# A change to a kernel

A Trainium2 kernel in raw Bass. Each change is traced through the code before it is run; then its result is given, and at the end why.

## The inputs

From the reference program:

~~~python
D_MODEL = 1024
BATCH = 1
SEQ = 1024
DEPTH = 1
DEC_BATCH = 8
DEC_SEQ = 8
PAST_LEN = 1024
PAGE_SIZE = 128
D_ATTN = D_MODEL // 2
D_SSM = D_MODEL - D_ATTN
H_A = 4
DV = D_ATTN // H_A
DQK = DV // 2
Q_BLOCK = 128
SSM_CH = 16
SSM_GROUPS = D_SSM // SSM_CH
SSM_P = 64
PEER_HEADS = 8
PEER_KEYS = 128
PEER_EXPERTS = PEER_KEYS * PEER_KEYS
PEER_TOPK = 16
PEER_DKEY = 256
PEER_DHALF = PEER_DKEY // 2
PEER_BLOCK = 128
ALPHA = (2.0 * DEPTH) ** 0.25
BETA = (8.0 * DEPTH) ** -0.25
EPS = 1e-5
MASK_VALUE = -1e30
kernel_name = "hymba_diffattn_s5_peer_step"
~~~

The reference program's inputs, by name, type and shape:

~~~text
x_prompt: float32 [1, 1024, 1024]
x_sample: float32 [8, 8, 1024]
cache_k: float32 [1, 80, 128, 4, 2, 64]
cache_v: float32 [1, 80, 128, 4, 128]
state_ssm_re: float32 [1, 8, 32, 64]
state_ssm_im: float32 [1, 8, 32, 64]
page_table: int32 [8, 8]
w_in: float32 [1, 1024, 2048]
lambda_q1: float32 [1, 64]
lambda_k1: float32 [1, 64]
lambda_q2: float32 [1, 64]
lambda_k2: float32 [1, 64]
attn_subln_g: float32 [1, 128]
ssm_lambda_re: float32 [1, 32, 64]
ssm_lambda_im: float32 [1, 32, 64]
ssm_log_dt: float32 [1, 32]
ssm_b_re: float32 [1, 32, 64, 16]
ssm_b_im: float32 [1, 32, 64, 16]
ssm_c_re: float32 [1, 32, 16, 64]
ssm_c_im: float32 [1, 32, 16, 64]
ssm_d: float32 [1, 32, 16]
ssm_w_glu: float32 [1, 512, 512]
ssm_b_glu: float32 [1, 512]
w_out: float32 [1, 1024, 1024]
ln1_g: float32 [1, 1024]
ln1_b: float32 [1, 1024]
peer_w_q: float32 [1, 1024, 2048]
peer_q_g: float32 [1, 256]
peer_sub_keys: float32 [1, 8, 2, 128, 128]
peer_u: float32 [1, 16384, 1024]
peer_v: float32 [1, 16384, 1024]
ln2_g: float32 [1, 1024]
ln2_b: float32 [1, 1024]
~~~

## The kernel

This version passes the check below. Parts that the changes do not touch are left out, as marked.

~~~python
import math
from contextlib import ExitStack
import numpy as np
import concourse.bass as bass
from concourse import mybir
from concourse.alu_op_type import AluOpType as ALU
F32 = mybir.dt.float32
I32 = mybir.dt.int32
U32 = mybir.dt.uint32
ACT = mybir.ActivationFunctionType
X = mybir.AxisListType.X
P = 128
DM = 1024
KC = DM // P
SEQ = 1024
NT = SEQ // P
DB, DS = 8, 8
SR = DB * DS
TR = SEQ + SR
DA = 512
H = 4
DQ = 64
DV = 128
G, C, SP_ = 32, 16, 64
GP = G // 2
L = 8
NCH = SEQ // L
NC = NCH + DB
PAST = 1024
PG = 8
EH = 8
TOP = 16
NK = EH * TOP
NKEY = 128
EPS = 1e-5
ALPHA = 2.0 ** 0.25
LAM_INIT = 0.8 - 0.6 * math.exp(0.0)
SLOPE = [2.0 ** (-8.0 * (h + 1) / H) for h in range(H)]
QSCALE = [DQ ** -0.5 / s for s in SLOPE]
MASKED = -1e34
LOW = -3.0e38
WB = SEQ - P
RING = 6
# ... lines 44 to 46 left out
MAGIC = 12582912.0
class Steps:
    def __init__(self, eng, sem):
        self.eng, self.sem, self.n = eng, sem, 0
    def __call__(self, ins):
        self.n += 1
        ins.then_inc(self.sem, 1)
        self.eng.wait_ge(self.sem, self.n)
    def restart(self):
        self.eng.sem_clear(self.sem)
        self.n = 0
def build(nc, a, o):
    top = ExitStack()
    with top:
        def alloc(ctx):
            def sb(name, shape, dt=F32):
                return ctx.enter_context(nc.sbuf_tensor(name, shape, dt))
            return sb
        sems = {}
        def sem(name):
            if name not in sems:
                sems[name] = top.enter_context(nc.semaphore(name))
            return sems[name]
        sb = alloc(top)
        ident = sb("ident", [P, P])
# ... lines 72 to 74 left out
        psum = top.enter_context(nc.psum_tensor("psum", [P, 8, 512], F32))
        bank = [psum[:, i, :] for i in range(8)]
        scr_q = nc.dram_tensor("scr_q", (P, H, TR), F32, kind="Internal").ap()
        scr_s = nc.dram_tensor("scr_s", (P, H, TR), F32, kind="Internal").ap()
        scr_u = nc.dram_tensor("scr_u", (G, C, L, NC), F32, kind="Internal").ap()
        scr_y = nc.dram_tensor("scr_y", (G, C, L, NC), F32, kind="Internal").ap()
        startup(nc, a, o, alloc, sem, ident, kT, vrows, neglam, bank, scr_q, scr_u, scr_y, scr_s)
        trunk(nc, a, o, alloc, sem, ident, kT, vrows, neglam, bank, psum, scr_q, scr_s)
def startup(nc, a, o, alloc, sem, ident, kT, vrows, neglam, bank, scr_q, scr_u, scr_y, scr_s):
    with ExitStack() as ctx:
# ... lines 85 to 100 left out
        BB = sb("BB", [P, 2, GP, C])
        bigA = sb("bigA", [P, G * P])
        bigB = sb("bigB", [P, 2 * GP * NC])
        CP = sb("CP", [P, 2, GP, L + 1, C])
        EX = sb("EX", [P, 2, GP, NCH])
# ... lines 106 to 108 left out
        BP = bigA[:, :].rearrange("p (n i j c) -> p n i j c", n=2, i=GP, j=L)
        T = bigA[:, :].rearrange("p (g c) -> p g c", g=G)
        W = bigB[:, 0:2 * GP * P].rearrange("p (i n c) -> p i n c", i=GP, n=2)
        HP = bigB[:, :].rearrange("p (n i c) -> p n i c", n=2, i=GP)
        K0 = tAB[0:C, :, :].rearrange("c a b -> c (a b)").rearrange("c (g m d) -> c g m d", g=G, m=L)
        V = kT[:, :, :].rearrange("p h t -> p (h t)").rearrange("p (n i c) -> p n i c", n=2, i=GP)
        U = vrows[:, :, :].rearrange("p t n -> p (t n)")[:, 0:G * NC].rearrange("p (g n) -> p g n", g=G)
# ... lines 116 to 125 left out
        CHUNK = [(0, 384), (384, 384), (768, TR - 768)]
        BLOCKS = [6, 7, 0, 1, 2, 3, 4, 5]
        U0, Q0, K_0, G0, V_0 = 0, 12, 24, 42, 62
        def rows_of(t):
            return P if t < NT else SR
        def glu_block(b):
            return (32 * b, 32) if b < 4 else (NCH, DB)
        def w_slot(i):
            return w[:, i % 3, :, :], f"w_in{i % 3}", 16 * (i // 3 + 1)
        with nc.Block() as block:
            @block.sync
            def _(sp):
                def w_load(i):
                    if i >= 3:
                        sp.wait_ge(sem("w_done"), i - 2)
                    sp.dma_start(w[:, i % 3, :, :], a["w_in"][BLOCKS[i]]).then_inc(sem(f"w_in{i % 3}"), 16)
                def x_load(c):
                    t0, n = CHUNK[c]
                    sp.dma_start(xT[:, :, t0:t0 + n], a["x_T"][:, :, t0:t0 + n]).then_inc(sem(f"xT_in{c}"), 16)
                def k_out(n):
                    blk, t = divmod(n, NT + 1)
                    rows = rows_of(t)
                    dst = k_rows[t * P:t * P + P, :] if t < NT else ks_rows
                    sp.wait_ge(sem("k_row"), n + 1)
                    sp.dma_start(dst[:, 256 * blk:256 * blk + 256], krow[:rows, n % 3, :]).then_inc(sem(f"k_out{n % 3}"), 16)
                def v_out(n):
                    blk, t = divmod(n, NT + 1)
                    rows = rows_of(t)
                    dst = v_rows[t * P:t * P + P, :] if t < NT else vs_rows
                    sp.wait_ge(sem("v_row"), n + 1)
                    sp.dma_start(dst[:, 256 * blk:256 * blk + 256], vrows[:rows, t, 256 * blk:256 * blk + 256])\
                      .then_inc(sem("v_out"), 16)
# ... lines 158 to 225 left out
            @block.gpsimd
            def _(pool):
                pool.memset(ident[:, :], 0.0).then_inc(sem("id0"), 1)
                pool.wait_ge(sem("id0"), 1)
                pool.affine_select(out=ident[:, :], in_=ident[:, :], compare_op=ALU.not_equal, fill=1.0,
                                   base=0, pattern=[[-1, P]], channel_multiplier=1).then_inc(sem("ident"), 1)
                pool.wait_ge(sem("ss_Wps"), 8)
                pool.memset(T, 0.0).then_inc(sem("T_zero"), 1)
            @block.tensor
            def _(pe):
                def ring(n):
                    if n >= 4:
                        pe.wait_ge(sem("z_ev"), n - 3)
                    return bank[n % 4]
                def columns(n, i, q, c):
                    slot, name, value = w_slot(i)
                    t0, cols = CHUNK[c]
                    pe.wait_ge(sem(name), value)
                    pe.wait_ge(sem(f"xT_in{c}"), 16)
                    out = ring(n)
                    for k in range(KC):
                        last = pe.matmul(out[:, 0:cols], slot[:, k, P * (q % 2):P * (q % 2) + P], xT[:, k, t0:t0 + cols],
                                         start=k == 0, stop=k == KC - 1)
                    last.then_inc(sem("z_ps"), 1)
                def rows(n, i, t):
                    slot, name, value = w_slot(i)
                    pe.wait_ge(sem(name), value)
                    r = rows_of(t)
                    out = ring(n)
                    for k in range(KC):
                        last = pe.matmul(out[:r, 0:256], xT[:, k, t * P:t * P + r], slot[:, k, :], start=k == 0, stop=k == KC - 1)
                    last.then_inc(sem("z_ps"), 1)
                def k_columns(n):
                    r = rows_of(n % (NT + 1))
                    pe.wait_ge(sem("k_row"), n + 1)
                    if n < 2:
                        pe.wait_ge(sem("ss_y"), GP // 3 + 1)
                    else:
                        pe.wait_ge(sem("k_Tcopied"), n - 1)
                    for c in range(2):
                        last = pe.transpose(bank[4 + n % 2][:, c * P:c * P + r], krow[:r, n % 3, c * P:(c + 1) * P], ident[:r, :r])
                    last.then_inc(sem("k_T"), 1)
# ... lines 268 to 353 left out
            def _(act):
# ... lines 355 to 368 left out
                def evict(n, u, scale):
# ... lines 370 to 374 left out
                    if u < 12:
                        ins = act.activation(st[:, u % 3, 0:cols].rearrange("p (j n) -> p j n", j=L),
                                             bank[n % 4][:, 0:cols].rearrange("p (n j) -> p j n", j=L), ACT.Copy)
                    else:
                        ins = act.activation(st[:, u % 3, 0:cols], bank[n % 4][:, 0:cols], ACT.Copy, scale=scale)
                    ins.then_inc(sem("z_ev"), 1)
# ... lines 381 to 431 left out
            def _(dve):
                step = Steps(dve, sem("dve_step"))
                tt, ts = dve.tensor_tensor, dve.tensor_scalar
                def cmul(ore, oim, ar, ai, br, bi, shape, neg_im=False):
# ... lines 436 to 445 left out
                    if neg_im:
                        step(tt(t1, t1, t2, ALU.add))
                        step(ts(oim, t1, -1.0, None, ALU.mult))
                    else:
                        step(tt(oim, t1, t2, ALU.add))
                dve.wait_ge(sem("lam_in"), 16)
# ... lines 452 to 587 left out
                u2 = B[:, 1, :, :].rearrange("p i c -> p (i c)")[:, 0:P].rearrange("p (b i) -> p b i", b=DB)
                for q, (x0, x1, op) in enumerate(((h0r, h0i, ALU.subtract), (h0i, h0r, ALU.add))):
                    tt(u1, x0, p8[0], ALU.mult)
                    step(tt(u2, x1, p8[1], ALU.mult))
                    step(tt(u1, u1, u2, op))
                    step(tt(tB[:, q * P:(q + 1) * P].rearrange("p (b i) -> p b i", b=DB), u1,
# ... lines 594 to 615 left out
                       .then_inc(sem("gl_mul"), 1)
def trunk(nc, a, o, alloc, sem, ident, kT, vrows, neglam, bank, psum, scr_q, scr_s):
    with ExitStack() as ctx:
        sb = alloc(ctx)
        w_out = sb("w_out_sb", [P, KC, DM])
        keysT = sb("keysT", [P, 2 * EH, NKEY])
        wq = sb("wq", [P, 2, KC, 2 * NKEY])
        lng = sb("lng", [P, 4, DM])
        subg = sb("subg", [P, DV])
        gk = sb("gk", [P, 2])
        bias = sb("bias", [P, SEQ + DS])
        qT = sb("qT", [P, H, P])
        oT = qT
        sT = sb("sT_t", [P, 4, P])
        E = sb("E", [P, 2 * SEQ])
        aT = sb("aT", [P, KC, P])
        x1 = sb("x1", [P, 2, DM])
        junk = sb("junk", [P, DM], mybir.dt.bfloat16)
        UV = sb("UV", [P, RING, 2 * DM])
        D = sb("D", [P, RING, SR])
        id2 = sb("id2", [P, SR])
        small = sb("small", [P, 64])
        bn = sb("bn", [P, 2, 6])
        mv = sb("mv", [P, 2])
        bn2 = sb("bn2", [P, 2, 6])
        mv2 = sb("mv2", [P, 2])
        qh = sb("qh", [P, 2 * NKEY])
        qTh = sb("qTh", [P, 2, P])
        sc = sb("sc", [P, 2, 2 * NKEY])
        sc2 = sb("sc2", [P, 2 * NKEY])
        cand = sb("cand", [P, TOP * TOP])
        vt = sb("vt", [P, 2 * EH, TOP])
        it = sb("it", [P, 2 * EH, TOP], U32)
        itf = sb("itf", [P, 2 * EH, TOP])
        best = sb("best", [P, EH, TOP])
        pos = sb("pos", [P, EH, TOP], U32)
        pf = sb("pf", [P, NK])
        key = sb("key", [P, NK])
        gcur = sb("gcur", [P, 2, NK])
        icur = sb("icur", [P, 2, NK], U32)
        iot_i = sc2[:, 0:TOP].bitcast(I32)
        iot = sb("iot", [P, TOP])
        acts = sb("acts", [P, RING])
        ge = sb("ge", [P, RING])
        wge = sb("wge", [P, RING])
        qbd = sb("qbd", [P, H, 64])
        vnew = sc[0:DS, :, :].rearrange("p a b -> p (a b)")
        PTn = sb("PTn", [DS, 64])
        sel = sb("sel", [64, P])
        rowc = sb("rowc", [64, 8])
        headm = sb("headm", [64, H])
        wm = sb("wm", [64, DS])
        rowi = sb("rowi", [64, 2], I32)
        pages = sb("pages", [1, DB * PG], I32)
        Kst = wq[:, :, :, :].rearrange("p s k n -> p s (k n)").rearrange("p s (g n) -> p s g n", n=DA)
        Ef = E[:, :]
        def S2(c, nk):
            return psum[:, 2 * c:2 * c + 2, :].rearrange("p b n -> p (b n)")[:, 0:nk]
        y_prompt = o[0].rearrange("b t d -> (b t) d")
        y_sample = o[1].rearrange("b t d -> (b t) d")
        ku = a["cache_k"].rearrange("d g t h c q -> (d g) t (h c q)")
        vu = a["cache_v"].rearrange("d g t h v -> (d g) t (h v)")
        table = a["peer_uv"]
        def wait(eng, name, value):
            if value > 0:
                eng.wait_ge(sem(name), value)
        def steps(t):
            return NK if t < NT else NK // 2
        def rows_of(t):
            return P if t < NT else SR
        def number(t, k):
            return NK * t + k
        def order(t):
            return range(EH) if t < NT else (0, 4, 1, 5, 2, 6, 3, 7)
        def groups(t):
            return ((0, 1), (1, 3), (3, 8)) if t < NT else ((0, 2), (2, 4), (4, 8))
        def group_of(t, k):
            p = k // TOP if t < NT else 2 * (k // TOP)
            return next(g for g, (p0, p1) in enumerate(groups(t)) if p < p1)
        def column(t, k):
            return k if t < NT else 2 * (k - k % TOP) + k % TOP
        def landed(n):
            return f"uv_in{n % RING}", 16 * (n // RING + 1)
        def sp_pages(sp, b, kind, half):
            for pg in range(4 * half, 4 * half + 4):
                page = sp.value_load(pages[0:1, PG * b + pg:PG * b + pg + 1], min_val=0, max_val=ku.shape[0] - 1)
                src, dst, name = (ku, Kst[:, pg // 4, pg % 4, :], f"s_K{half}") if kind == "k" else \
                    (vu, vrows[:, pg, :], "s_V")
                sp.dma_start(dst, src[bass.ds(page, 1), :, :].rearrange("g t n -> (g t) n")).then_inc(sem(name), 16)
        def sp_front(sp, t):
            wait(sp, "h_ready", 2 * t)
            rows = rows_of(t)
            sp.dma_start(qT[:, :, :rows], scr_q[:, :, t * P:t * P + rows]).then_inc(sem("q_in"), 16)
            sp.dma_start(sT[:, :, :rows], scr_s[:, :, t * P:t * P + rows]).then_inc(sem("sT_in"), 16)
            if t == NT:
                wait(sp, "pages_in", 16)
                wait(sp, "q_ps", EH * NT)
                sp_pages(sp, 0, "k", 0)
                sp_pages(sp, 0, "k", 1)
                for b in range(DB):
                    wait(sp, "s_O", b)
                    sp_pages(sp, b, "v", 0)
                    sp_pages(sp, b, "v", 1)
                    if b == 0:
                        wait(sp, "topk_done", EH * NT)
                    sp.dma_start(vnew, vrows[DS * b:DS * b + DS, NT, :]).then_inc(sem("vnew_in"), 16)
                    if b < DB - 1:
                        for half in range(2):
                            wait(sp, "s_KTps", 8 * b + 4 * half + 4)
                            sp_pages(sp, b + 1, "k", half)
                wait(sp, "s_KTps", 8 * DB)
            wait(sp, "y_out3", 16 * (t - 1))
            sp.dma_start(x1[:, t % 2, :], a["x_all"][t * P:(t + 1) * P, :]).then_inc(sem("xin"), 16)
            if t == 0:
                sp.dma_start(w_out[:, :, :], a["w_out"][0].rearrange("(k p) n -> p k n", p=P)).then_inc(sem("w_out_in"), 16)
                for n, name in enumerate(("ln1_g", "ln1_b", "ln2_g", "ln2_b")):
                    sp.dma_start(lng[:, n, :], a[name][0, :].partition_broadcast(P)).then_inc(sem("ln_in"), 16)
            for e in range(EH):
                wait(sp, "q_ps", 8 * t + e - 1)
                sp.dma_start(wq[:, e % 2, :, :], a["peer_w_q"][order(t)[e]]).then_inc(sem(f"wq_in{e % 2}"), 16)
                if t == NT and e == EH - 2:
                    sp_spread(sp, 0)
        def sp_spread(sp, g):
            if g == 0:
                wait(sp, "x1_ready", NT + 1)
                sp.dma_start(x1[SR:P, NT % 2, :], x1[0:SR, NT % 2, :]).then_inc(sem("spread"), 16)
            p0, p1 = groups(NT)[g]
            wait(sp, "cur_ready", 3 * NT + g + 1)
            for cur in (icur, gcur):
                pairs = cur[:, NT % 2, TOP * p0:TOP * p1].rearrange("p (q s k) -> p s q k", s=2, k=TOP)
                sp.dma_start(pairs[SR:P, 0, :, :], pairs[0:SR, 1, :, :]).then_inc(sem("spread"), 16)
        def pool_gather(pool, t, k):
            n = number(t, k)
            g = group_of(t, k)
            wait(pool, "cur_ready", 3 * t + g + 1)
            if t == NT:
                wait(pool, "spread", 16 + 32 * (g + 1))
            wait(pool, "vsum_done", n - RING + 1)
            pool.indirect_dma_start(out=UV[:, n % RING, :], out_offset=None, in_=table,
                                    in_offset=bass.IndirectOffsetOnAxis(ap=icur[:, t % 2, column(t, k):column(t, k) + 1], axis=0))\
                .then_inc(sem(f"uv_in{n % RING}"), 16)
        def pe_scores(pe, t, h):
            wait(pe, "q_in", 16 * t + 16)
            if h == 0:
                wait(pe, "sc_ready", EH * t)
            wait(pe, "aT_ready", 4 * t + h)
            nk = P * (t + 1)
            for c in range(2):
                for k0 in range(0, nk, 512):
                    n = min(512, nk - k0)
                    last = pe.matmul(bank[2 * c + k0 // 512][:, 0:n], qT[64 * c:64 * c + 64, h, :],
                                     kT[64 * c:64 * c + 64, h, k0:k0 + n], start=True, stop=True)
            last.then_inc(sem("scores"), 1)
        def pe_map_columns(pe, t, h):
            wait(pe, "map_ready", 4 * t + h + 1)
            nk = P * (t + 1)
            for j in range(t + 1):
                last = pe.transpose(bank[j // 4][:, j % 4 * P:(j % 4 + 1) * P], Ef[:, nk + j * P:nk + (j + 1) * P], ident[:, :])
            last.then_inc(sem("aT_ps"), 1)
        def pe_values(pe, t, h):
            wait(pe, "aT_ready", 4 * t + h + 1)
            for j in range(t + 1):
                last = pe.matmul(bank[4][:, h * DV:(h + 1) * DV], aT[:, j, :], vrows[:, j, h * DV:(h + 1) * DV],
                                 start=j == 0, stop=j == t)
            last.then_inc(sem("o_ready"), 1)
        def pe_sample_keys(pe, b, r):
            for pg in (2 * r, 2 * r + 1):
                if pg % 4 == 0:
                    wait(pe, f"s_K{pg // 4}", 64 * (b + 1))
                wait(pe, "s_KT", 8 * b + pg - 1)
                for h in range(H):
                    last = pe.transpose(bank[(3, 5)[pg % 2]][:, h * P:(h + 1) * P],
                                        Kst[:, pg // 4, pg % 4, h * P:(h + 1) * P], ident[:, :])
                last.then_inc(sem("s_KTps"), 1)
        def pe_sample_scores(pe, b, half):
            if half == 0:
                wait(pe, "q_in", 16 * NT + 16)
                wait(pe, "s_KT", 8 * b + 8)
                wait(pe, "s_qbd", b + 1)
                wait(pe, "s_Om", b)
            for e, (k0, n) in list(enumerate(((0, 512), (512, 512), (SEQ + DS * b, DS))))[half:2 * half + 1]:
                for h in range(H):
                    last = pe.matmul(bank[e][0:64, 0:n], qbd[:, h, :], kT[:, h, k0:k0 + n], start=h == 0, stop=h == H - 1)
            if half:
                last.then_inc(sem("s_scores"), 1)
        def pe_sample_map(pe, b):
            wait(pe, "s_exp", b + 1)
            for pg in range(PG):
                pe.transpose(bank[0][:, 64 * pg:64 * pg + 64], Ef[0:64, P * pg:P * pg + P], ident[0:64, 0:64])
            pe.transpose(bank[1][0:DS, 0:64], Ef[0:64, SEQ:SEQ + DS], ident[0:64, 0:64]).then_inc(sem("s_PTps"), 1)
        def pe_sample_values(pe, b):
            wait(pe, "s_PT", b + 1)
            wait(pe, "s_V", 128 * (b + 1))
            wait(pe, "vnew_in", 16 * (b + 1))
            for pg in range(PG):
                pe.matmul(bank[2][0:64, :], aT[:, pg, 0:64], vrows[:, pg, :], start=pg == 0, stop=False)
            pe.matmul(bank[2][0:64, :], PTn[:, :], vnew, start=False, stop=True).then_inc(sem("s_O"), 1)
        def pe_sample_sum(pe, b):
            wait(pe, "s_Om", b + 1)
            pe.matmul(bank[4][0:64, :], sel[:, 56 - DS * b:120 - DS * b], Ef[0:64, SEQ + 16:SEQ + 16 + DA],
                      start=b == 0, stop=b == DB - 1).then_inc(sem("s_acc"), 1)
        def pe_output(pe, t, r):
            rows = rows_of(t)
            if r == 3:
                wait(pe, "on_ready", t + 1)
                for h in range(H):
                    last = pe.transpose(bank[5][:, h * P:h * P + rows], Ef[:rows, h * P:(h + 1) * P], ident[:rows, :rows])
                last.then_inc(sem("oT_ps"), 1)
            if r in (5, 6):
                wait(pe, "oT_ready", t + 1)
                wait(pe, "sT_in", 16 * t + 16)
                wait(pe, "w_out_in", 16)
                e = r - 5
                for k in range(KC):
                    cols = (oT if k < 4 else sT)[:, k % 4, :rows]
                    last = pe.matmul(bank[e][:rows, :], cols, w_out[:, k, 512 * e:512 * e + 512],
                                     start=k == 0, stop=k == KC - 1)
                last.then_inc(sem("h_ready"), 1)
            if r == 13:
                wait(pe, "x1_ready", t + 1)
                for k in range(KC):
                    last = pe.transpose(bank[2 + k // 4][:, k % 4 * P:k % 4 * P + rows], x1[:rows, t % 2, k * P:(k + 1) * P],
                                        ident[:rows, :rows])
                last.then_inc(sem("x1T_ps"), 1)
        def pe_head(pe, t, e, r):
            n = EH * t + e
            rows = rows_of(t)
            if r == 0:
                if e == 0:
                    wait(pe, "x1T_ready", t + 1)
                wait(pe, f"wq_in{e % 2}", 64 * t + 16 * (e // 2) + 16)
                wait(pe, "q_copied", n)
                for k in range(KC):
                    last = pe.matmul(bank[4][:rows, 0:2 * NKEY], aT[:, k, :rows], wq[:, e % 2, k, :], start=k == 0, stop=k == KC - 1)
                last.then_inc(sem("q_ps"), 1)
            if r == 2:
                wait(pe, "q_copied", n + 1)
                for c in range(2):
                    last = pe.transpose(bank[5][:, c * P:c * P + rows], qh[:rows, c * NKEY:(c + 1) * NKEY], ident[:rows, :rows])
                last.then_inc(sem("qT_ps"), 1)
            if r == 4:
                wait(pe, "sc_ready", n)
                wait(pe, "qT_ready", n + 1)
                wait(pe, "keys_ready", 1)
                for c in range(2):
                    last = pe.matmul(bank[0][:rows, c * NKEY:(c + 1) * NKEY], qTh[:, c, :rows], keysT[:, 2 * order(t)[e] + c, :],
                                     start=True, stop=True)
                last.then_inc(sem("sc_ps"), 1)
        def pe_front(pe, t, f):
            if t < NT:
                h, r = divmod(f, AT)
                if h < H:
                    if r == 0:
                        pe_scores(pe, t, h)
                    if r == 8:
                        pe_map_columns(pe, t, h)
                    if r == 10:
                        pe_values(pe, t, h)
            else:
                b, r = divmod(f, ST)
                if 1 <= b <= DB and r == 2:
                    pe_sample_values(pe, b - 1)
# ... lines 878 to 963 left out
        def act_combine(act, t, g, r):
            rows = rows_of(t)
            p0, p1 = groups(t)[g]
            if r == 1:
                wait(act, "qs_ready", 3 * t + g + 1)
                act.activation(small[:rows, 40 + p0:40 + p1], small[:rows, 32 + p0:32 + p1], ACT.Sqrt).then_inc(sem("qr_ready"), 1)
            if r == 3:
                wait(act, "lg_ready", 3 * t + g + 1)
                act.activation(gcur[:rows, t % 2, TOP * p0:TOP * p1].rearrange("p (e k) -> p e k", k=TOP), best[:rows, p0:p1, :],
                               ACT.Exp).then_inc(sem("ex_ready"), 1)
        def act_front(act, t, f):
            if t < NT:
                h, r = divmod(f, AT)
                if h < H:
                    act_attention(act, t, h, r)
            else:
                act_sample(act, *divmod(f, ST))
            act_output(act, t, f - base(t))
            for e, r in heads_at(t, f):
                act_head(act, t, e, r)
            for g in range(3):
                act_combine(act, t, g, f - combine_at(t, g))
        def act_expert(act, t, k):
            n = number(t, k)
            j = n % RING
            wait(act, "dot_done", n + 1)
            act.activation(ge[:, j:j + 1], acts[:, j:j + 1], ACT.Gelu).then_inc(sem("gelu_done"), 1)
            wait(act, "gelu_done", n + 1)
            act.activation(wge[:, j:j + 1], ge[:, j:j + 1], ACT.Copy, scale=gcur[:, t % 2, column(t, k):column(t, k) + 1])\
               .then_inc(sem("gated"), 1)
            wait(act, "gated", n + 1)
            act.activation(D[:, j, :], id2[:, :], ACT.Copy, scale=wge[:, j:j + 1])\
               .then_inc(sem("diag_done"), 1)
        def act_finish(act, t, part):
            if part == 0:
                wait(act, "var2_ready", t + 1)
                rows = rows_of(t)
                act.activation(small[:rows, 19:20], small[:rows, 18:19], ACT.Sqrt).then_inc(sem("sd2_ready"), 1)
            if part == 1:
                wait(act, "y_ready", t + 1)
                dst = y_prompt[t * P:(t + 1) * P, :] if t < NT else y_sample
                act.dma_start(dst, x1[:rows_of(t), t % 2, :]).then_inc(sem("y_out3"), 16)
        def dve_attention(dve, step, t, h, r):
            nk = P * (t + 1)
# ... lines 1008 to 1024 left out
        def dve_sample_setup(dve, step):
            wait(dve, "aT_ps", 4 * NT)
            step(dve.tensor_scalar(bias[0:64, 0:WB], bias[0:64, 0:WB], rowc[:, 6:7], None, ALU.add))
            step(dve.tensor_scalar(bias[0:64, WB:SEQ], bias[0:64, WB - P:WB], float(P), None, ALU.add))
            step(dve.tensor_scalar(bias[0:64, SEQ:], iot[0:64, 0:DS], rowc[:, 0:1], None, ALU.subtract))
            step(dve.tensor_scalar(wm[:, 0:DS], bias[0:64, SEQ:], 0.0, MASKED, ALU.is_gt, ALU.mult))
            step(dve.tensor_tensor(bias[0:64, SEQ:], bias[0:64, SEQ:], wm[:, 0:DS], ALU.add))
        def dve_sample(dve, step, b, r):
# ... lines 1033 to 1041 left out
            if b < DB and r == 5:
                wait(dve, "s_acc", b)
                wait(dve, "s_scores", b + 1)
                S = psum[0:64, 0:3, :].rearrange("p b n -> p (b n)")[:, 0:SEQ + DS]
# ... lines 1046 to 1060 left out
        def layer_norm(dve, step, x, rows, gain, stats, agg, col, var_sem, sd_sem, n, part):
# ... lines 1062 to 1074 left out
            if part == 2:
                return dve.tensor_tensor(x[:rows, :], x[:rows, :], lng[:rows, gain + 1, :], ALU.add)
        def dve_output(dve, step, t, r):
            rows = rows_of(t)
            x = x1[:, t % 2, :]
            if r == 0:
                if t < NT:
                    wait(dve, "o_ready", 4 * t + 4)
                else:
                    wait(dve, "s_acc", DB)
                step(dve.tensor_copy(Ef[:rows, 0:DA], bank[4][:rows, :]))
# ... lines 1086 to 1103 left out
                wait(dve, "h_ready", 2 * t + 2)
                for e in range(2):
                    ins = dve.scalar_tensor_tensor(out=x[:rows, 512 * e:512 * e + 512], in0=x[:rows, 512 * e:512 * e + 512],
                                                   scalar=ALPHA, in1=bank[e][:rows, :], op0=ALU.mult, op1=ALU.add)
                step(ins)
            if r in (10, 11, 12):
                ins = layer_norm(dve, step, x, rows, 0, bn, mv, 16, "var_ready", "sd_ready", t + 1, r - 10)
                if r == 12:
                    ins.then_inc(sem("x1_ready"), 1)
        def dve_topk(dve, step, src, scratch, vals, idxs):
            step(dve.max(vals[:, 0:8], src))
            step(dve.max_index(idxs[:, 0:8], vals[:, 0:8], src))
            step(dve.match_replace(scratch, vals[:, 0:8], src, LOW))
            step(dve.max(vals[:, 8:16], scratch))
            step(dve.max_index(idxs[:, 8:16], vals[:, 8:16], scratch))
        def dve_head(dve, step, t, e, r):
            rows = rows_of(t)
            if r in (6, 7):
                c = r - 6
                wait(dve, "sc_ready", EH * t + e + 1)
                dve_topk(dve, step, sc[:rows, e % 2, c * NKEY:(c + 1) * NKEY], sc2[:rows, 0:NKEY],
                         vt[:rows, 2 * e + c, :], it[:rows, 2 * e + c, :])
                if c:
                    dve.sem_inc(sem("topk_done"), 1)
            if r == 8:
                cv = cand[:rows, :].rearrange("p (i j) -> p i j", i=TOP)
                step(dve.tensor_tensor(cv, vt[:rows, 2 * e, :].rearrange("p (i u) -> p i u", u=1).broadcast_to((rows, TOP, TOP)),
                                       vt[:rows, 2 * e + 1, :].rearrange("p (u j) -> p u j", u=1).broadcast_to((rows, TOP, TOP)),
                                       ALU.add))
            if r == 9:
                dve_topk(dve, step, cand[:rows, :], sc2[:rows, :], best[:rows, e, :], pos[:rows, e, :])
        def dve_combine(dve, step, t, g, r):
            rows = rows_of(t)
            p0, p1 = groups(t)[g]
            ng = p1 - p0
            cols = slice(TOP * p0, TOP * p1)
            eq = Ef[:rows, 0:ng * TOP * TOP].rearrange("p (e k i) -> p e k i", e=ng, k=TOP)
            scale = small[:rows, 40 + p0:40 + p1]
            top = small[:rows, 48 + p0:48 + p1]
            def wide(v):
                return v.rearrange("p (e u) -> p e u", u=1).broadcast_to((rows, ng, TOP))
            if r == 0:
                wait(dve, "q_copied", EH * t + p1)
                dve.tensor_scalar(small[:rows, 32 + p0:32 + p1], small[:rows, 24 + p0:24 + p1], 1.0 / (2 * NKEY), EPS,
                                  ALU.mult, ALU.add).then_inc(sem("qs_ready"), 1)
                step(dve.tensor_copy(itf[:rows, 2 * p0:2 * p1, :], it[:rows, 2 * p0:2 * p1, :]))
            if r == 2:
                wait(dve, "qr_ready", 3 * t + g + 1)
                step(dve.reciprocal(scale, scale))
                step(dve.tensor_copy(top, best[:rows, p0:p1, 0]))
                step(dve.tensor_tensor(best[:rows, p0:p1, :], best[:rows, p0:p1, :], wide(top), ALU.subtract))
                dve.tensor_tensor(best[:rows, p0:p1, :], best[:rows, p0:p1, :], wide(scale), ALU.mult)\
                   .then_inc(sem("lg_ready"), 1)
            for c, (op, n) in enumerate(((ALU.logical_shift_right, 4), (ALU.bitwise_and, 15))):
                if r == 2 * c:
                    step(dve.tensor_scalar(icur[:rows, t % 2, cols], pos[:rows, p0:p1, :].rearrange("p e k -> p (e k)"), n, None, op))
                    step(dve.tensor_copy(pf[:rows, cols], icur[:rows, t % 2, cols]))
                    step(dve.tensor_tensor(eq, pf[:rows, cols].rearrange("p (e k u) -> p e k u", e=ng, u=1)
                                           .broadcast_to((rows, ng, TOP, TOP)),
                                           iot[:rows, :].rearrange("p (a b i) -> p a b i", a=1, b=1).broadcast_to((rows, ng, TOP, TOP)),
                                           ALU.is_equal))
                if r == 2 * c + 1:
                    keys = itf[:rows, 2 * p0:2 * p1, :].rearrange("p (e c) i -> p e c i", c=2)[:, :, c:c + 1, :]\
                        .broadcast_to((rows, ng, TOP, TOP))
                    step(dve.tensor_tensor(eq, eq, keys, ALU.mult))
                    step(dve.reduce_sum((key, pf)[c][:rows, cols], eq, X))
            if r == 4:
                step(dve.scalar_tensor_tensor(out=key[:rows, cols], in0=key[:rows, cols], scalar=float(NKEY), in1=pf[:rows, cols],
                                              op0=ALU.mult, op1=ALU.add))
                wait(dve, "ex_ready", 3 * t + g + 1)
                gates = gcur[:rows, t % 2, cols].rearrange("p (e k) -> p e k", e=ng)
                step(dve.reduce_sum(top, gates, X))
                step(dve.reciprocal(top, top))
                step(dve.tensor_tensor(gates, gates, wide(top), ALU.mult))
                step(dve.tensor_copy(icur[:rows, t % 2, cols], key[:rows, cols]))
                dve.sem_inc(sem("cur_ready"), 1)
        def dve_front(dve, step, t, f):
            if t < NT:
                h, r = divmod(f, AT)
                if h < H:
                    dve_attention(dve, step, t, h, r)
            else:
                if f == 0:
                    dve_sample_setup(dve, step)
                dve_sample(dve, step, *divmod(f, ST))
            dve_output(dve, step, t, f - base(t))
            for e, r in heads_at(t, f):
                dve_head(dve, step, t, e, r)
            for g in range(3):
                dve_combine(dve, step, t, g, f - combine_at(t, g))
        def dve_expert(dve, t, k):
            n = number(t, k)
            dve.wait_ge(sem(landed(n)[0]), landed(n)[1])
            wait(dve, "dot_done", n)
            dve.tensor_tensor_reduce(out=junk[:, :], in0=UV[:, n % RING, 0:DM], in1=x1[:, t % 2, :], scale=1.0,
                                     scalar=0.0, op0=ALU.mult, op1=ALU.add, accum_out=acts[:, n % RING:n % RING + 1])\
               .then_inc(sem("dot_done"), 1)
        def dve_sum(dve, step, t):
            x = x1[:, t % 2, :]
            wait(dve, "vsum_done", number(t, steps(t)))
            wait(dve, "dot_done", number(t, steps(t)))
            halves = ((0, 0), (1, 1)) if t < NT else ((0, 0), (0, 1))
            for e in range(2):
                for d, r in halves:
                    q = 64 * (e ^ r)
                    out = x[64 * d:64 * d + 64, 512 * e:512 * e + 512]
                    scale = ALPHA if t < NT or r == 0 else 1.0
                    step(dve.scalar_tensor_tensor(out=out, in0=out, scalar=scale, in1=bank[6 + r][q:q + 64, :],
                                                  op0=ALU.mult, op1=ALU.add))
            dve.sem_inc(sem("sum_read"), 1)
        def dve_finish(dve, step, t, part):
            ins = layer_norm(dve, step, x1[:, t % 2, :], rows_of(t), 2, bn2, mv2, 18, "var2_ready", "sd2_ready", t + 1, part)
            if part == 2:
                ins.then_inc(sem("y_ready"), 1)
        AT = 12
        ST = 6
        def base(t):
            return 4 * AT if t < NT else ST * DB + 6
        def heads_from(t, e):
            return base(t) + 15 + (5 if t < NT else 4) * e
        def heads_at(t, f):
            return [(e, f - heads_from(t, e)) for e in range(EH) if 0 <= f - heads_from(t, e) < 10]
        def combine_at(t, g):
            return heads_from(t, groups(t)[g][1] - 1) + 10
        def lead(t):
            return combine_at(t, 0) + 5
        def fronts(t, k):
            own = [(t, lead(t) + k)]
            return own + [(t + 1, k - NK + lead(t + 1))] if t < NT and k >= NK - lead(t + 1) else own
        with nc.Block() as block:
            @block.sync
            def _(sp):
                sp.dma_start(pages[:, :], a["page_table"].rearrange("(o b) g -> o (b g)", o=1)).then_inc(sem("pages_in"), 16)
                sp.dma_start(keysT[:, :, :], a["peer_keys"]).then_inc(sem("keys_in"), 16)
                with nc.allow_non_contiguous_dma(reason="1 KB in all"):
                    sp.dma_start(gk[:, :], a["peer_q_g"][0].rearrange("(c d) -> d c", c=2)).then_inc(sem("keys_in"), 16)
                sp.dma_start(subg[:, :], a["attn_subln_g"][0, :].partition_broadcast(P)).then_inc(sem("keys_in"), 16)
                for t in range(NT + 1):
                    sp_front(sp, t)
                sp_spread(sp, 1)
                sp_spread(sp, 2)
                sp.wait_ge(sem("y_out3"), 16 * (NT + 1))
            @block.gpsimd
            def _(pool):
                pool.iota(Ef[:, 0:SEQ].bitcast(I32), [[1, SEQ]], base=P - SEQ, channel_multiplier=-1).then_inc(sem("iota"), 1)
                pool.iota(iot_i, [[1, TOP]], base=0, channel_multiplier=0).then_inc(sem("iota"), 1)
                pool.iota(rowi[:, :], [[0, 2]], base=0, channel_multiplier=1).then_inc(sem("iota"), 1)
                pool.memset(qbd[:, :, :], 0.0).then_inc(sem("iota"), 1)
                for t in range(NT + 1):
                    for k in range(steps(t)):
                        pool_gather(pool, t, k)
            @block.tensor
            def _(pe):
                for f in range(lead(0)):
                    pe_front(pe, 0, f)
                for t in range(NT + 1):
                    for k in range(steps(t)):
                        for u, f in fronts(t, k):
                            pe_front(pe, u, f)
                        pe_expert(pe, t, k)
            @block.scalar
            def _(act):
                for f in range(lead(0)):
                    act_front(act, 0, f)
                for t in range(NT + 1):
                    for k in range(steps(t)):
                        act_expert(act, t, k)
                        for u, f in fronts(t, k):
                            act_front(act, u, f)
                        if t and k in (4, 7):
                            act_finish(act, t - 1, (k - 4) // 3)
                act_finish(act, NT, 0)
                act_finish(act, NT, 1)
            @block.vector
            def _(dve):
                step = Steps(dve, sem("dve_step3"))
                dve.wait_ge(sem("keys_in"), 48)
                dve.wait_ge(sem("iota"), 4)
                step(dve.tensor_copy(bias[:, 0:SEQ], Ef[:, 0:SEQ].bitcast(I32)))
                step(dve.tensor_scalar(Ef[:, 0:SEQ], bias[:, 0:SEQ], 0.0, MASKED, ALU.is_gt, ALU.mult))
                step(dve.tensor_tensor(bias[:, 0:SEQ], bias[:, 0:SEQ], Ef[:, 0:SEQ], ALU.add))
                step(dve.tensor_copy(iot[:, :], iot_i))
                step(dve.tensor_tensor(id2[:, :], ident[:, 0:SR], ident[:, SR:P], ALU.add))
                step(dve.tensor_scalar(subg[:, :], subg[:, :], 1.0 - LAM_INIT, None, ALU.mult))
                for c in range(2):
                    ins = dve.tensor_scalar(keysT[:, :, :].rearrange("p (e c) n -> p c e n", c=2)[:, c, :, :],
                                            keysT[:, :, :].rearrange("p (e c) n -> p c e n", c=2)[:, c, :, :],
                                            gk[:, c:c + 1], None, ALU.mult)
                step(ins)
                dve.sem_inc(sem("keys_ready"), 1)
                q, slope, mw, hf, cf, rf = (rowc[:, n:n + 1] for n in range(6))
                step(dve.tensor_copy(rf, rowi[:, 0:1]))
                for dst, sh, mask in ((q, 0, DS - 1), (cf, 3, 1), (hf, 4, H - 1)):
                    step(dve.tensor_scalar(rowi[:, 1:2], rowi[:, 0:1], sh, mask, ALU.arith_shift_right, ALU.bitwise_and))
                    step(dve.tensor_copy(dst, rowi[:, 1:2]))
                step(dve.tensor_tensor(rowc[:, 6:7], rf, q, ALU.subtract))
                step(dve.tensor_scalar(rowc[:, 6:7], rowc[:, 6:7], float(SEQ - P - PAST), None, ALU.add))
                step(dve.tensor_scalar(mw, neglam[0:64, :], -1.0, None, ALU.add))
                step(dve.tensor_scalar(mw, mw, cf, 1.0, ALU.mult, ALU.add))
                step(dve.tensor_scalar(headm[:, :], iot[0:64, 0:H], hf, None, ALU.is_equal))
                step(dve.tensor_scalar(slope, headm[:, 0:1], SLOPE[0], None, ALU.mult))
                for h in range(1, H):
                    step(dve.scalar_tensor_tensor(out=slope, in0=headm[:, h:h + 1], scalar=SLOPE[h], in1=slope,
                                                  op0=ALU.mult, op1=ALU.add))
                step(dve.memset(sel[:, :], 0.0))
                step(dve.tensor_scalar(sel[:, 56:56 + DS], iot[0:64, 0:DS], q, None, ALU.is_equal))
                for f in range(lead(0)):
                    dve_front(dve, step, 0, f)
                for t in range(NT + 1):
                    for k in range(steps(t)):
                        if t and k == 2:
                            dve_sum(dve, step, t - 1)
                        dve_expert(dve, t, k)
                        for u, f in fronts(t, k):
                            dve_front(dve, step, u, f)
                        if t and k in (3, 5, 6):
                            dve_finish(dve, step, t - 1, (3, 5, 6).index(k))
                dve_sum(dve, step, NT)
                for part in range(3):
                    dve_finish(dve, step, NT, part)
_INS = ["x_all", "x_T", "cache_k", "cache_v", "page_table", "w_in", "lambdas", "attn_subln_g", "ssm_prm", "ssm_d",
        "ssm_w_glu", "ssm_b_glu", "w_out", "ln1_g", "ln1_b", "peer_w_q", "peer_q_g", "peer_keys", "peer_uv",
        "ln2_g", "ln2_b"]
_OUTS = [(1, SEQ, DM), (DB, DS, DM), (1, 1, SEQ, H, 2, DQ), (1, 1, SEQ, H, DV), (1, 1, G, SP_), (1, 1, G, SP_),
         (1, DB, DS, H, 2, DQ), (1, DB, DS, H, DV), (1, DB, G, SP_), (1, DB, G, SP_)]
def kernel(**inputs):
    import numpy as _np
    import concourse.bacc as _bacc
    from concourse import mybir as _mybir
    from concourse.bass_utils import run_bass_kernel_spmd as _run
    nc = _bacc.Bacc("TRN2", target_bir_lowering=False, num_devices=1)
    data = {n: _np.ascontiguousarray(v) for n, v in inputs.items()}
    xp, xs = data.pop("x_prompt"), data.pop("x_sample")
    data["x_all"] = _np.concatenate([xp.reshape(SEQ, DM), xs.reshape(SR, DM), _np.zeros((P - SR, DM), xp.dtype)])
    data["x_T"] = _np.ascontiguousarray(data["x_all"][:TR].T.reshape(KC, P, TR).transpose(1, 0, 2))
    data["w_in"] = _np.ascontiguousarray(data["w_in"][0].reshape(KC, P, 8, 256).transpose(2, 1, 0, 3))
    data["lambdas"] = _np.stack([data.pop(f"lambda_{n}")[0] for n in ("q1", "k1", "q2", "k2")])
    cols = [data.pop(f"ssm_lambda_{n}")[0].reshape(GP, P).T for n in ("re", "im")]
    cols.append(_np.repeat(data.pop("ssm_log_dt")[0].reshape(GP, 2).T, SP_, axis=0))
    for n in ("re", "im"):
        cols.append(data.pop(f"ssm_b_{n}")[0].reshape(GP, P, C).transpose(1, 0, 2).reshape(P, GP * C))
    for n in ("re", "im"):
        cols.append(data.pop(f"ssm_c_{n}")[0].reshape(GP, 2, C, SP_).transpose(1, 3, 0, 2).reshape(P, GP * C))
    for n in ("re", "im"):
        cols.append(data.pop(f"state_ssm_{n}")[0].reshape(DB, GP, P).transpose(2, 0, 1).reshape(P, DB * GP))
    data["ssm_prm"] = _np.ascontiguousarray(_np.concatenate(cols, axis=1))
    data["ssm_d"] = _np.ascontiguousarray(data["ssm_d"][0].T)
    data["ssm_b_glu"] = _np.ascontiguousarray(data["ssm_b_glu"][0].reshape(4, P).T)
    data["ssm_w_glu"] = _np.ascontiguousarray(data["ssm_w_glu"][0].reshape(4, P, DA).transpose(1, 0, 2))
    data["peer_uv"] = _np.concatenate([data.pop("peer_u")[0], data.pop("peer_v")[0]], axis=1)
    data["peer_keys"] = _np.ascontiguousarray(data.pop("peer_sub_keys")[0].transpose(3, 0, 1, 2)).reshape(P, 2 * EH, NKEY)
    data["peer_w_q"] = _np.ascontiguousarray(data["peer_w_q"][0].reshape(KC, P, EH, 2 * NKEY).transpose(2, 1, 0, 3))
    arrays, ins = {}, {}
    for n in _INS:
        arrays[f"in_{n}"] = data[n]
        ins[n] = nc.dram_tensor(f"in_{n}", data[n].shape, _mybir.dt.from_np(data[n].dtype), kind="ExternalInput").ap()
    outs = [nc.dram_tensor(f"out_{i}", shape, _mybir.dt.float32, kind="ExternalOutput").ap()
            for i, shape in enumerate(_OUTS)]
    build(nc, ins, outs)
    r = _run(nc, [arrays], core_ids=[0])
    return tuple(r.results[0][f"out_{i}"] for i in range(len(_OUTS)))
~~~

## The check

Each version is built for the chip and then run in the instruction-level simulator with its race detector on. The run must end, and the outputs must be finite and agree with the reference within bounds. A version can fail by a data race, a semaphore race, a deadlock, NaN or inf, wrong values, a read of memory that it has not written, or a refusal by the build. The simulator fills memory that was never written with NaN and refuses most reads of bytes that still belong to an earlier tile.

## Change 1, to the kernel above

~~~diff
--- before.py
+++ after.py
@@ -738,18 +738,18 @@
         def sp_spread(sp, g):
             if g == 0:
                 wait(sp, "x1_ready", NT + 1)
-                sp.dma_start(x1[SR:P, NT % 2, :], x1[0:SR, NT % 2, :]).then_inc(sem("spread"), 16)
+                sp.dma_start(x1[SR:P, NT % 2, :], x1[0:SR, NT % 2, :]).then_inc(sem("spread0"), 16)
             p0, p1 = groups(NT)[g]
             wait(sp, "cur_ready", 3 * NT + g + 1)
             for cur in (icur, gcur):
                 pairs = cur[:, NT % 2, TOP * p0:TOP * p1].rearrange("p (q s k) -> p s q k", s=2, k=TOP)
-                sp.dma_start(pairs[SR:P, 0, :, :], pairs[0:SR, 1, :, :]).then_inc(sem("spread"), 16)
+                sp.dma_start(pairs[SR:P, 0, :, :], pairs[0:SR, 1, :, :]).then_inc(sem(f"spread{g}"), 16)
         def pool_gather(pool, t, k):
             n = number(t, k)
             g = group_of(t, k)
             wait(pool, "cur_ready", 3 * t + g + 1)
             if t == NT:
-                wait(pool, "spread", 16 + 32 * (g + 1))
+                wait(pool, f"spread{g}", 32 if g else 48)
             wait(pool, "vsum_done", n - RING + 1)
             pool.indirect_dma_start(out=UV[:, n % RING, :], out_offset=None, in_=table,
                                     in_offset=bass.IndirectOffsetOnAxis(ap=icur[:, t % 2, column(t, k):column(t, k) + 1], axis=0))\
@@ -1226,7 +1226,7 @@
         def combine_at(t, g):
             return heads_from(t, groups(t)[g][1] - 1) + 10
         def lead(t):
-            return combine_at(t, 0) + 5
+            return combine_at(t, 1) + 5
         def fronts(t, k):
             own = [(t, lead(t) + k)]
             return own + [(t + 1, k - NK + lead(t + 1))] if t < NT and k >= NK - lead(t + 1) else own
~~~

### Trace

1. Hunks.
- `sp_spread`: the x1 copy increments `spread0`; each icur/gcur copy increments `spread{g}`.
- `pool_gather`: for t == NT the wait becomes `spread{g}` at 48 for g = 0, else 32. Buffers are unchanged; one semaphore becomes three.
- `lead(t)`: uses `combine_at(t, 1)`, so it moves the interleaving of `fronts` with experts on PE, ACT and DVE, and the length of the three prologue loops.

2. Spread counts. g = 0 issues x1, icur and gcur: 3 x 16 = 48. g = 1 and g = 2 issue two each: 32. Each wait equals the whole total of its semaphore, so no later DMA can fill in for a missing one; the Trainium skill's DMA page says only the full increment proves that data landed. No other printed line names `spread`. Two more semaphores against the 256 on the core, of which some are reserved, leave no visible trouble, though the full count cannot be formed.

3. Numbers for `lead`. For t < 8: base 48, heads start at 63+5e, combines at 73, 83, 108; lead goes 78 to 88. For t = 8: base 54, heads 69+4e, combines 83, 91, 107; lead goes 88 to 96.

4. Is every front step still run once, in order? Prologue runs f = 0..87. In tile 0, k = 0 runs f = 88; k = 40 begins tile 1 at f = 0; k = 127 gives f = 87; tile 1 resumes at 88. For tile 7, `NK - lead(8)` = 32, so sample f = 0..95 lies in k = 32..127, then 96..159 in tile 8. Tile t's last combine step is f = 112, k = 24, before 32 or 40. Fronts keep their mutual order, so the single copies of Ef, aT, best, pos, vt and `it` meet the same front sequence as before.

5. Do indices arrive before they are gathered? Group 1 ends at f = 87, before k = 0; its first use is k = 16. Group 2 ends at k = 24, first use k = 48. In tile 8, group 1 ends at f = 95 and group 2 at f = 111, k = 15, with first use at k = 32. `cur_ready` still rises in group order.

6. Does SP reach the spreads? `sp_spread(sp, 0)` stands between wq loads 6 and 7. Load 6 needs q_ps 69, reached by head e = 4 at f = 85; the spread needs cur_ready 25 at f = 87. Load 7 needs q_ps 70 (e = 5, f = 89), and PE uses it at f = 97, which is k = 1 of tile 8. Spreads 1 and 2 follow. No wait points backwards.

7. Could the bank 6/7 handover stall? `dve_sum(t-1)` runs at k = 2, after DVE fronts lead and lead+1. `pe_expert` is omitted; should it hold at k = 0 for `sum_read`, PE would have issued fronts only through lead. For t < 8, f = 89 on DVE is e = 4, r = 6, whose PE score matmul is r = 4 at f = 87; e = 5, r = 0 falls at f = 88, also issued. For t = 8, f = 97 is e = 5 r = 8, e = 6 r = 4 and e = 7 r = 0; DVE needs only r = 8, computed from its own vt. The new leads sit 10 and 8 further on, whole multiples of the head spacings 5 and 4, so the phase of the omitted `act_head` steps is the old one. That closes the suspicion on printed evidence.

8. x1 reuse. Load of tile t+1 waits y_out3 16*t; tile t-1 goes out at k = 7 of tile t (`act_finish` part 1). The next front begins at k = 40, or 32 for the sample tile, so no cycle. Finishes at k = 3..7 use bn2, mv2 and column 18, apart from the front's bn, mv and 16.

9. gcur and icur parity. Tile t+1's combine g = 0 now starts at k = 113 of tile t and writes parity (t+1)%2, last used by tile t-1. DVE has by then passed `landed` for all those gathers, and ACT's reads precede its Exp, with `ex_ready` ordering DVE's gate writes.

10. Upper rows in tile 8. `dve_expert` reads x1[64:128] and ACT reads gcur[64:128]; both follow `uv_in`, whose gather waited `spread0` 48 or, for later groups, `spread1`/`spread2` 32.

11. Weighing. No fault follows. The riskiest new access is the group 0 gather while group 1's copies may already be in flight; `wait(pool, f"spread{g}", 32 if g else 48)` closes it by separate semaphores. The omitted bodies leave some doubt. Forecast: the version passes.

Verdict before the run: it passes the check (chance of passing: 88 in 100).

### Result

The version passed the check. It also gave the right result on a Trainium2 chip.

## Why change 1 passed

A near version failed with a semaphore race:

~~~text
SemaphoreRace: SP (I-4513) increments semaphore 177:spread from 48 to 64 and is not ordered after Pool (I-9641)'s wait for it >= 48, which can be met by SP (I-4506) (incremented it to 16), SP (I-4508) (incremented it to 32), SP (I-4509) (incremented it to 48) and also by SP (I-4508) (incremented it to 32), SP (I-4509) (incremented it to 48) and this update: on hardware the wait may pass after either.
~~~

From that version to this one:

~~~diff
--- before.py
+++ after.py
@@ -739,10 +739,10 @@
             if g == 0:
                 wait(sp, "x1_ready", NT + 1)
-                sp.dma_start(x1[SR:P, NT % 2, :], x1[0:SR, NT % 2, :]).then_inc(sem("spread"), 16)
+                sp.dma_start(x1[SR:P, NT % 2, :], x1[0:SR, NT % 2, :]).then_inc(sem("spread0"), 16)
             p0, p1 = groups(NT)[g]
             wait(sp, "cur_ready", 3 * NT + g + 1)
             for cur in (icur, gcur):
                 pairs = cur[:, NT % 2, TOP * p0:TOP * p1].rearrange("p (q s k) -> p s q k", s=2, k=TOP)
-                sp.dma_start(pairs[SR:P, 0, :, :], pairs[0:SR, 1, :, :]).then_inc(sem("spread"), 16)
+                sp.dma_start(pairs[SR:P, 0, :, :], pairs[0:SR, 1, :, :]).then_inc(sem(f"spread{g}"), 16)
         def pool_gather(pool, t, k):
             n = number(t, k)
@@ -750,5 +750,5 @@
             wait(pool, "cur_ready", 3 * t + g + 1)
             if t == NT:
-                wait(pool, "spread", 16 + 32 * (g + 1))
+                wait(pool, f"spread{g}", 32 if g else 48)
             wait(pool, "vsum_done", n - RING + 1)
             pool.indirect_dma_start(out=UV[:, n % RING, :], out_offset=None, in_=table,
~~~

The likeliest break is the group 0 gather in the sample tile. With `return combine_at(t, 1) + 5`, `lead(8)` is 96, while group 1's combine ends at f = 95. Its `cur_ready` of 26 therefore rises before DVE waits for any tile 8 gather, and SP may issue group 1's copies while Pool still waits for group 0's.

The line `wait(pool, f"spread{g}", 32 if g else 48)` keeps this right: 48 on `spread0` can come only from the x1, icur and gcur copies.

The near version counted all copies on `spread`. Its message shows I-4513 (likely group 1's icur copy) raising 48 to 64. The wait for 48 could be met by I-4508, I-4509 and I-4513, without I-4506 (likely the x1 copy). The advice, one semaphore per in-flight slot because later completions can fill the count, is in the skill's DMA page; the message shows a wait for 48 whose count a later completion can fill.

In the starting kernel `lead(8)` was 88, so group 1 ended at k = 7, after `dve_expert` had waited for gathers that follow Pool's wait for 48. That ordering protected the shared semaphore. By count, group 2 against the wait for 80 lost it too (f = 111: k = 23 before, k = 15 now, with the first group 1 gather at k = 16); no message names that pair.

The trace in hindsight. The forecast was right. Step 2 decided it: 48 and 32 are the whole totals of their semaphores. Step 5 supplied the order (group 1 done before k = 0), and step 11 named the exact exposure that the near version failed on.

Step 9: "now starts at k = 113 of tile t" holds for t up to 6; for t = 7 the sample tile's combine begins at f = 83, so 83 + 128 - 96 gives k = 115. Its conclusion stands.

Step 7 leaned on left-out `pe_expert` and `act_head`; the run shows that no stall follows. The pass also settles step 2's uncounted semaphore total. The counts 78 to 88, 88 to 96, k = 40 and k = 24 recompute as written.

To carry over. When a schedule shift lets a later group of DMAs issue before an earlier group's wait has passed, check whether both count on one semaphore; a wait that equals the whole total of its own group's semaphore cannot be met by the other group.
